# GpSimd expert loop: how register-valued semaphore waits are held before the next Pool instruction

A Trainium2 kernel in raw Bass, reviewed for correctness before it was run.

## The reference

~~~python
import functools
import jax, jax.numpy as jnp
from jax import lax
import numpy as np
D_MODEL = 1024
BATCH = 1
SEQ = 256
DEPTH = 1
DEC_BATCH = 8
DEC_SEQ = 1
PAST_LEN = 1024
PAGE_SIZE = 128
D_RNN = 1024
N_LRU_BLOCKS = 4
LRU_BLOCK = D_RNN // N_LRU_BLOCKS
CONV_W = 4
LRU_C = 8.0
HEAD_DIM = 128
HEADS_PER_GROUP = 4
GROUPS = ((128, 1), (512, 4), (2048, 16))
N_GROUPS = len(GROUPS)
N_HEADS = N_GROUPS * HEADS_PER_GROUP
QKV_W = N_HEADS * HEAD_DIM
ATT_OUT = HEADS_PER_GROUP * HEAD_DIM
ROT_DIM = HEAD_DIM // 4
ROPE_THETA = 500000.0
N_EXPERTS = 32
TOP_K = 4
D_FF = 1024
SWIGLU_LIMIT = 7.0
SWIGLU_ALPHA = 1.702
MOE_BLOCK = 128
PLE_DIM = 256
EPS = 1e-6
IN_SIZES = (D_RNN, D_RNN, QKV_W, QKV_W, QKV_W, D_MODEL, D_MODEL)
N_IN = sum(IN_SIZES)
kernel_name = 'hybrid_rglru_dilated_swa_moe_step'
def rmsnorm(x, g):
    xf = x.astype(jnp.float32)
    y = xf * lax.rsqrt(jnp.mean(xf * xf, axis=-1, keepdims=True) + EPS)
    return (y * g.astype(jnp.float32)).astype(x.dtype)
def partial_rope(x, pos):
    half = ROT_DIM // 2
    freqs = jnp.float32(ROPE_THETA) ** (-jnp.arange(half, dtype=jnp.float32) * (2.0 / ROT_DIM))
    ang = pos.astype(jnp.float32)[:, None] * freqs[None, :]
    cos = jnp.cos(ang)[None, :, None, :]
    sin = jnp.sin(ang)[None, :, None, :]
    xf = x.astype(jnp.float32)
    x1 = xf[..., :half]
    x2 = xf[..., half:ROT_DIM]
    out = jnp.concatenate([x1 * cos - x2 * sin, x2 * cos + x1 * sin, xf[..., ROT_DIM:]], axis=-1)
    return out.astype(x.dtype)
def causal_conv(x, buf, w, b):
    T = x.shape[1]
    xp = jnp.concatenate([buf.astype(x.dtype), x], axis=1)
    y = sum(xp[:, k:k + T] * w[k] for k in range(CONV_W)) + b
    return y, xp[:, -(CONV_W - 1):]
def rglru(x, h0, w_a, b_a, w_x, b_x, lam):
    xf = x.astype(jnp.float32)
    xb = xf.reshape(*xf.shape[:-1], N_LRU_BLOCKS, LRU_BLOCK)
    r = jax.nn.sigmoid(jnp.einsum('btnc,ncd->btnd', xb, w_a.astype(jnp.float32)).reshape(xf.shape) + b_a.astype(jnp.float32))
    i = jax.nn.sigmoid(jnp.einsum('btnc,ncd->btnd', xb, w_x.astype(jnp.float32)).reshape(xf.shape) + b_x.astype(jnp.float32))
    log_a = -LRU_C * r * jax.nn.softplus(-lam.astype(jnp.float32))
    a = jnp.exp(log_a)
    u = jnp.sqrt(-jnp.expm1(2.0 * log_a)) * (i * xf)
    def step(h, au):
        a_t, u_t = au
        h = a_t * h + u_t
        return h, h
    h_last, hs = lax.scan(step, h0.astype(jnp.float32), (a.transpose(1, 0, 2), u.transpose(1, 0, 2)))
    return hs.transpose(1, 0, 2).astype(x.dtype), h_last.astype(h0.dtype)
def band_dilated_attention(q, k, v, window, dil):
    B, S, H, D = q.shape
    bl = window // dil
    span = bl * dil
    s_pad = -(-S // span) * span
    nb = s_pad // span
    def blocks(t):
        t = jnp.pad(t, ((0, 0), (0, s_pad - S), (0, 0), (0, 0)))
        t = t.reshape(B, nb * bl, dil, H, D).transpose(0, 2, 1, 3, 4)
        return t.reshape(B, dil, nb, bl, H, D)
    def with_prev(t):
        prev = jnp.pad(t, ((0, 0), (0, 0), (1, 0), (0, 0), (0, 0), (0, 0)))[:, :, :nb]
        return jnp.concatenate([prev, t], axis=3)
    qb = blocks(q).astype(jnp.float32)
    k2 = with_prev(blocks(k)).astype(jnp.float32)
    v2 = with_prev(blocks(v)).astype(jnp.float32)
    s = jnp.einsum('brnqhd,brnkhd->brnhqk', qb, k2) * (HEAD_DIM ** -0.5)
    qi = jnp.arange(bl)[:, None] + bl
    kj = jnp.arange(2 * bl)[None, :]
    rel = qi - kj
    band = (rel >= 0) & (rel <= bl)
    has_prev = (jnp.arange(nb)[:, None, None] > 0) | (kj[None] >= bl)
    mask = band[None] & has_prev
    s = jnp.where(mask[None, None, :, None], s, -jnp.inf)
    lse = jax.nn.logsumexp(s, axis=-1)
    p = jnp.exp(s - lse[..., None])
    o = jnp.einsum('brnhqk,brnkhd->brnqhd', p, v2)
    o = o.reshape(B, dil, nb * bl, H, D).transpose(0, 2, 1, 3, 4).reshape(B, s_pad, H, D)[:, :S]
    lse = lse.transpose(0, 1, 2, 4, 3).reshape(B, dil, nb * bl, H).transpose(0, 2, 1, 3).reshape(B, s_pad, H)[:, :S]
    return o, lse
def gathered_dilated_attention(q, k_all, v_all, n_past, window, dil):
    T = q.shape[1]
    nk = window // dil + 1
    idx = n_past + jnp.arange(T)[:, None] - dil * jnp.arange(nk)[None, :]
    valid = idx >= 0
    idx = jnp.maximum(idx, 0)
    kg = k_all[:, idx].astype(jnp.float32)
    vg = v_all[:, idx].astype(jnp.float32)
    s = jnp.einsum('bthd,btjhd->bthj', q.astype(jnp.float32), kg) * (HEAD_DIM ** -0.5)
    s = jnp.where(valid[None, :, None, :], s, -jnp.inf)
    lse = jax.nn.logsumexp(s, axis=-1)
    p = jnp.exp(s - lse[..., None])
    o = jnp.einsum('bthj,btjhd->bthd', p, vg)
    return o, lse
def combine_groups(outs, lses, dtype):
    o = jnp.stack(outs, axis=0)
    w = jax.nn.softmax(jnp.stack(lses, axis=0), axis=0)
    att = jnp.sum(w[..., None] * o, axis=0)
    B, T = att.shape[:2]
    return att.reshape(B, T, ATT_OUT).astype(dtype)
def attend_prompt(q, k, v):
    S = q.shape[1]
    outs, lses, news = [], [], []
    for g, (window, dil) in enumerate(GROUPS):
        sl = slice(g * HEADS_PER_GROUP, (g + 1) * HEADS_PER_GROUP)
        o, lse = band_dilated_attention(q[:, :, sl], k[:, :, sl], v[:, :, sl], window, dil)
        outs.append(o)
        lses.append(lse)
        wp = min(window, S)
        news.append(jnp.stack([k[:, S - wp:, sl], v[:, S - wp:, sl]], axis=2))
    return combine_groups(outs, lses, q.dtype), news
def attend_sample(q, k, v, caches):
    outs, lses, news = [], [], []
    for g, (window, dil) in enumerate(GROUPS):
        sl = slice(g * HEADS_PER_GROUP, (g + 1) * HEADS_PER_GROUP)
        cache = caches[g]
        wb = cache.shape[1]
        k_all = jnp.concatenate([cache[:, :, 0], k[:, :, sl].astype(cache.dtype)], axis=1)
        v_all = jnp.concatenate([cache[:, :, 1], v[:, :, sl].astype(cache.dtype)], axis=1)
        o, lse = gathered_dilated_attention(q[:, :, sl], k_all, v_all, wb, window, dil)
        outs.append(o)
        lses.append(lse)
        news.append(jnp.stack([k_all[:, -wb:], v_all[:, -wb:]], axis=2))
    return combine_groups(outs, lses, q.dtype), news
def moe(x, w_router, b_router, w_gu, b_gu, w_down, b_down):
    N, D = x.shape
    logits = x.astype(jnp.float32) @ w_router.astype(jnp.float32) + b_router.astype(jnp.float32)
    top_v, top_e = lax.top_k(logits, TOP_K)
    gates = jax.nn.softmax(top_v, axis=-1)
    na = N * TOP_K
    flat_e = top_e.reshape(na)
    order = jnp.argsort(flat_e)
    sorted_e = flat_e[order]
    sorted_tok = order // TOP_K
    counts = jnp.bincount(flat_e, length=N_EXPERTS)
    padded = (counts + MOE_BLOCK - 1) // MOE_BLOCK * MOE_BLOCK
    pad_end = jnp.cumsum(padded)
    pad_start = pad_end - padded
    start = jnp.cumsum(counts) - counts
    dest = pad_start[sorted_e] + jnp.arange(na) - start[sorted_e]
    nb = -(-na // MOE_BLOCK) + N_EXPERTS
    rows = nb * MOE_BLOCK
    row_tok = jnp.full((rows,), N, jnp.int32).at[dest].set(sorted_tok.astype(jnp.int32))
    row_gate = jnp.zeros((rows,), jnp.float32).at[dest].set(gates.reshape(na)[order])
    blk_e = jnp.minimum(jnp.searchsorted(pad_end, jnp.arange(nb) * MOE_BLOCK, side='right'), N_EXPERTS - 1)
    xpad = jnp.concatenate([x, jnp.zeros((1, D), x.dtype)], axis=0)
    xb = xpad[row_tok].reshape(nb, MOE_BLOCK, D)
    def expert_rows(args):
        xblk, e = args
        gu = xblk @ w_gu[e] + b_gu[e]
        gate = jnp.minimum(gu[:, :D_FF], SWIGLU_LIMIT)
        up = jnp.clip(gu[:, D_FF:], -SWIGLU_LIMIT, SWIGLU_LIMIT)
        hmid = (up + 1.0) * (gate * jax.nn.sigmoid(SWIGLU_ALPHA * gate))
        return hmid @ w_down[e] + b_down[e]
    yb = lax.map(expert_rows, (xb, blk_e))
    y = yb.reshape(rows, D) * row_gate[:, None].astype(x.dtype)
    return jnp.zeros((N + 1, D), x.dtype).at[row_tok].add(y)[:N]
def layer(x, ple, conv_buf, h0, pos, attend, lw):
    B, T, _ = x.shape
    h = rmsnorm(x, lw['g_mix'])
    z = h @ lw['w_in']
    xr, gr, q, k, v, g_lru, g_att = jnp.split(z, np.cumsum(IN_SIZES)[:-1].tolist(), axis=-1)
    xc, conv_new = causal_conv(xr, conv_buf, lw['conv_w'], lw['conv_b'])
    yr, h_new = rglru(xc, h0, lw['w_rg_a'], lw['b_rg_a'], lw['w_rg_x'], lw['b_rg_x'], lw['lru_lambda'])
    b_lru = (yr * jax.nn.gelu(gr)) @ lw['w_br_lru']
    q = partial_rope(rmsnorm(q.reshape(B, T, N_HEADS, HEAD_DIM), lw['g_q']), pos)
    k = partial_rope(rmsnorm(k.reshape(B, T, N_HEADS, HEAD_DIM), lw['g_k']), pos)
    v = v.reshape(B, T, N_HEADS, HEAD_DIM)
    att, kv_new = attend(q, k, v)
    b_att = att @ lw['w_br_att']
    merged = jax.nn.sigmoid(g_lru) * b_lru + jax.nn.sigmoid(g_att) * b_att
    x = x + merged @ lw['w_out']
    hf = rmsnorm(x, lw['g_ffn'])
    x = x + moe(hf.reshape(B * T, D_MODEL), lw['w_router'], lw['b_router'], lw['w_gu'], lw['b_gu'], lw['w_down'], lw['b_down']).reshape(B, T, D_MODEL)
    x = x + jax.nn.sigmoid(rmsnorm(x, lw['g_ple']) @ lw['w_ple_gate']) * (ple.astype(x.dtype) @ lw['w_ple'])
    return x, kv_new, conv_new, h_new
def setup_inputs(seed: int = 0) -> dict:
    key = jax.random.key(seed)
    ks = iter(jax.random.split(key, 40))
    def nrm(shape, scale=1.0):
        return jax.random.normal(next(ks), shape, jnp.float32) * scale
    L = DEPTH
    wbs = [min(w, PAST_LEN) for w, _ in GROUPS]
    a0 = jax.random.uniform(next(ks), (L, D_RNN), jnp.float32, 0.9, 0.999)
    s0 = a0 ** (1.0 / LRU_C)
    lru_lambda = jnp.log(s0) - jnp.log1p(-s0)
    return {
        'x_prompt': nrm((BATCH, SEQ, D_MODEL)),
        'x_sample': nrm((DEC_BATCH, DEC_SEQ, D_MODEL)),
        'cache_kv_g0': nrm((L, DEC_BATCH, wbs[0], 2, HEADS_PER_GROUP, HEAD_DIM)),
        'cache_kv_g1': nrm((L, DEC_BATCH, wbs[1], 2, HEADS_PER_GROUP, HEAD_DIM)),
        'cache_kv_g2': nrm((L, DEC_BATCH, wbs[2], 2, HEADS_PER_GROUP, HEAD_DIM)),
        'state_conv': nrm((L, DEC_BATCH, CONV_W - 1, D_RNN)),
        'state_h': nrm((L, DEC_BATCH, D_RNN), 0.5),
        'p_prompt': nrm((L, BATCH, SEQ, PLE_DIM)),
        'p_sample': nrm((L, DEC_BATCH, DEC_SEQ, PLE_DIM)),
        'g_mix': 1.0 + nrm((L, D_MODEL), 0.02),
        'w_in': nrm((L, D_MODEL, N_IN), D_MODEL ** -0.5),
        'conv_w': nrm((L, CONV_W, D_RNN), CONV_W ** -0.5),
        'conv_b': nrm((L, D_RNN), 0.01),
        'w_rg_a': nrm((L, N_LRU_BLOCKS, LRU_BLOCK, LRU_BLOCK), LRU_BLOCK ** -0.5),
        'b_rg_a': nrm((L, D_RNN), 0.01),
        'w_rg_x': nrm((L, N_LRU_BLOCKS, LRU_BLOCK, LRU_BLOCK), LRU_BLOCK ** -0.5),
        'b_rg_x': nrm((L, D_RNN), 0.01),
        'lru_lambda': lru_lambda,
        'g_q': 1.0 + nrm((L, HEAD_DIM), 0.02),
        'g_k': 1.0 + nrm((L, HEAD_DIM), 0.02),
        'w_br_lru': nrm((L, D_RNN, D_MODEL), D_RNN ** -0.5),
        'w_br_att': nrm((L, ATT_OUT, D_MODEL), ATT_OUT ** -0.5),
        'w_out': nrm((L, D_MODEL, D_MODEL), D_MODEL ** -0.5),
        'g_ffn': 1.0 + nrm((L, D_MODEL), 0.02),
        'w_router': nrm((L, D_MODEL, N_EXPERTS), D_MODEL ** -0.5),
        'b_router': nrm((L, N_EXPERTS), 0.01),
        'w_gu': nrm((L, N_EXPERTS, D_MODEL, 2 * D_FF), D_MODEL ** -0.5),
        'b_gu': nrm((L, N_EXPERTS, 2 * D_FF), 0.01),
        'w_down': nrm((L, N_EXPERTS, D_FF, D_MODEL), D_FF ** -0.5),
        'b_down': nrm((L, N_EXPERTS, D_MODEL), 0.01),
        'g_ple': 1.0 + nrm((L, D_MODEL), 0.02),
        'w_ple_gate': nrm((L, D_MODEL, D_MODEL), D_MODEL ** -0.5),
        'w_ple': nrm((L, PLE_DIM, D_MODEL), PLE_DIM ** -0.5),
    }
def reference(x_prompt, x_sample, cache_kv_g0, cache_kv_g1, cache_kv_g2, state_conv, state_h, p_prompt, p_sample,
              g_mix, w_in, conv_w, conv_b, w_rg_a, b_rg_a, w_rg_x, b_rg_x, lru_lambda, g_q, g_k,
              w_br_lru, w_br_att, w_out, g_ffn, w_router, b_router, w_gu, b_gu, w_down, b_down,
              g_ple, w_ple_gate, w_ple):
    B, S, _ = x_prompt.shape
    T = x_sample.shape[1]
    pos_p = jnp.arange(S, dtype=jnp.int32)
    pos_s = PAST_LEN + jnp.arange(T, dtype=jnp.int32)
    xp, xs = x_prompt, x_sample
    kvp = [[], [], []]
    kvs = [[], [], []]
    conv_p, h_p, conv_s, h_s = [], [], [], []
    for l in range(DEPTH):
        lw = dict(g_mix=g_mix[l], w_in=w_in[l], conv_w=conv_w[l], conv_b=conv_b[l], w_rg_a=w_rg_a[l],
                  b_rg_a=b_rg_a[l], w_rg_x=w_rg_x[l], b_rg_x=b_rg_x[l], lru_lambda=lru_lambda[l],
                  g_q=g_q[l], g_k=g_k[l], w_br_lru=w_br_lru[l], w_br_att=w_br_att[l], w_out=w_out[l],
                  g_ffn=g_ffn[l], w_router=w_router[l], b_router=b_router[l], w_gu=w_gu[l], b_gu=b_gu[l],
                  w_down=w_down[l], b_down=b_down[l], g_ple=g_ple[l], w_ple_gate=w_ple_gate[l], w_ple=w_ple[l])
        conv0 = jnp.zeros((B, CONV_W - 1, D_RNN), xp.dtype)
        h0 = jnp.zeros((B, D_RNN), xp.dtype)
        xp, kv_new_p, cp, hp = layer(xp, p_prompt[l], conv0, h0, pos_p, attend_prompt, lw)
        caches = (cache_kv_g0[l], cache_kv_g1[l], cache_kv_g2[l])
        xs, kv_new_s, cs, hs = layer(xs, p_sample[l], state_conv[l], state_h[l], pos_s,
                                     functools.partial(attend_sample, caches=caches), lw)
        for g in range(N_GROUPS):
            kvp[g].append(kv_new_p[g])
            kvs[g].append(kv_new_s[g])
        conv_p.append(cp)
        h_p.append(hp)
        conv_s.append(cs)
        h_s.append(hs)
    return (xp, xs,
            jnp.stack(kvp[0]), jnp.stack(kvp[1]), jnp.stack(kvp[2]), jnp.stack(conv_p), jnp.stack(h_p),
            jnp.stack(kvs[0]), jnp.stack(kvs[1]), jnp.stack(kvs[2]), jnp.stack(conv_s), jnp.stack(h_s))
_drawn_inputs = setup_inputs
def setup_inputs(seed=0):
    import zlib
    import numpy as np
    out = dict(_drawn_inputs(seed))
    spreads = {}
    factors = {'g_mix': 2.785,
     'b_rg_a': 26.754,
     'b_rg_x': 22.699,
     'g_q': 4.609,
     'g_k': 4.121,
     'b_gu': 8.0,
     'b_down': 31.106,
     'g_ple': 200.0,
     'g_ffn': 2.685}
    for name, (base, spread) in spreads.items():
        noise = np.random.default_rng([zlib.crc32(name.encode()), seed]).standard_normal(out[name].shape)
        drawn = base * np.exp(spread * noise) if base else spread * noise
        out[name] = __import__('jax').numpy.asarray(drawn.astype(out[name].dtype))
    for name, factor in factors.items():
        out[name] = (out[name] * factor).astype(out[name].dtype)
    return out
~~~

## The kernel before

This version passed the check below.

Parts that the change does not touch are left out, as marked.

~~~python
from contextlib import ExitStack
from types import SimpleNamespace
import concourse.bass as bass
from concourse import mybir
P = 128
D = 1024
KT = D // P
NP, NS = 256, 8
T = NP + NS
HD = 128
HPG = 4
NG = 3
NHEAD = NG * HPG
E = 32
TOPK = 4
NFEAT = 43
BLK = [(0, 128), (128, 128), (256, NS)]
WB = (128, 512, 1024)
DIL = (1, 4, 16)
SKEYS = (128, 128, 64)
CH = 512
NPIECE = 17
LOOP_A = 8
ZQ, ZK, ZX, ZGR, ZV, ZGL, ZGA = 0, 12, 24, 32, 40, 52, 60
NZ = 68
SCALE = HD ** -0.5
LIMIT, ALPHA, LRU_C = 7.0, 1.702, 8.0
FW, FCB, FBA, FBX, FLAM, FGM, FGF, FGP, FSC, FSH = 0, 4, 5, 6, 7, 8, 9, 10, 11, 35
C_ID, C_ONE, C_TRI, C_MASK0, C_MASK1 = 0, 128, 256, 384, 768
C_IOTA, C_EOFF, C_ETAB, C_TOK, C_VALID, C_EPS, NCST = 1536, 1568, 1600, 1632, 1635, 1638, 1640
CAP = 128
TK_OUT = (0, 32, 80, 128, 176)
VT_OUT = 80
NCHUNK = 3
ROWS = NCHUNK * E * CAP
ALU = mybir.AluOpType
ACT = mybir.ActivationFunctionType
AX = mybir.AxisListType.X
F32 = mybir.dt.float32
I32 = mybir.dt.int32
U32 = mybir.dt.uint32
SEMS = """sq_ok ss_sum rms_ok h_ok v_in cst_in x_in rope_in win0 win1 win2 win3 z_done z_evac sq_qk qkn_mm qkn_ev
qk_normed rot_in roped conv_done conv_out wrg_in gate_mm gate_ev kt0_in kt1_in kt2_in ss_mm ss_ev ss_prod
ss_rows sp_exp sp_ready st_mm st_ev sd_ready sb_mm sb_ev spv_mm satt tk_mm tk_ev tk_out vt_out h_out at_sc
at_s at_nm at_e at_p at_t at_pt at_pv at_ev nsp lru_l lru_th lru_e lru_c lru_s lru_a lru_y lru_yg gelu_z sig_z
wba_in wbl_in wout_in ba_mm ba_ev bl_mm bl_ev merged wo_mm wo_ev res_in wr_in lg_mm ht_mm ht_ev ht_out rk_mm
rt_exp oh_ready rt_ready tab_z tab_put tab_in cnt_ready xg_in idx_ok brow_in bc0 bc1 bcd g0_mm u0_mm g1_mm
u1_mm d0_mm d1_mm w0 w1 w2 w3 w4 w5 t_mm t_cp gmin sig h0_ok h1_ok ps0_rd ps1_rd y_ev y_out yk0_in yk1_in
yk2_in moe_ok mt_mm mt_ev wpg_in wpl_in pg_mm pg_ev pl_mm pl_ev y_ok out_done kv_copy dve act o_w o_idx o_x
o_b o_bc o_st o_t o_tc o_gu o_g o_sig o_h o_d o_y o_yk o_add o_dve""".split()
def build(nc, a):
    with ExitStack() as ctx:
        def sb(name, shape, dt=F32):
            return ctx.enter_context(nc.sbuf_tensor(name, shape, dt))
        S = SimpleNamespace(**{n: ctx.enter_context(nc.semaphore(n)) for n in SEMS})
        PS = ctx.enter_context(nc.psum_tensor("PS", [P, 8, CH], F32))
        ring = sb("ring", [P, 6, 4096])
        Zb = sb("Zb", [P, NZ * T])
        Z = Zb[:, :].rearrange("p (n t) -> p n t", t=T)
        cst = sb("cst", [P, NCST])
        feat = sb("feat", [P, KT, NFEAT])
        gqk = sb("gqk", [P, 2])
        hT = sb("hT", [P, KT, T])
        xc = sb("xc", [P, KT, T])
        lt = sb("lt", [P, KT, T])
        attT = sb("attT", [P, HPG, T])
        rope = attT[0:32, 0:2, :]
        rstd = sb("rstd", [P, T])
        sm = sb("sm", [P, 64])
        nsp = sb("nsp", [P, 6, KT])
        sct = sb("sct", [P, 96])
        prod = sb("prod", [P, 96])
        srow = sb("srow", [32, 324])
        sdiag = sb("sdiag", [32, 3, 32])
        sptt = sb("sptt", [P, 96])
        brt = sb("brt", [1, E])
        W2 = ring[:, 4:6, :].rearrange("p a n -> p (a n)")
        sq_qk = W2[:, 0:24 * T]
        rot = W2[0:32, 0:24 * T].rearrange("p (n t) -> p n t", t=T)
        vtok = W2[:, 0:3072].rearrange("p (b n) -> p b n", b=2)
        sS = W2[:, 3072:4608].rearrange("p (b n) -> p b n", b=2)
        sPT = W2[:, 4608:6144].rearrange("p (b n) -> p b n", b=2)
        stage = W2[:, 6144:7680]
        wrg = ring[:, 1, :].rearrange("p (a n c d) -> p a n c d", a=2, n=4, c=2)
        kts = [ring[:, 2, :].rearrange("p (s k) -> p s k", s=32), ring[:, 3, :].rearrange("p (s k) -> p s k", s=32),
               ring[:, 0, 0:2048].rearrange("p (s k) -> p s k", s=32)]
        vts = [ring[:, s, :].rearrange("p (b n) -> p b n", b=NS) for s in (1, 2, 3)]
        wba = ring[:, 0, :].rearrange("p (k n) -> p k n", k=4)
        wbl = [ring[:, s, :].rearrange("p (k n) -> p k n", k=4) for s in (1, 2)]
        wout = [ring[:, s, :].rearrange("p (k n) -> p k n", k=4) for s in (3, 0)]
        pos = [0]
        def zb(shape, dt=None):
            n = 1
            for s in shape[1:]:
                n *= s
            v = Zb[0:shape[0], pos[0]:pos[0] + n]
            pos[0] += n
            if dt is not None:
                v = v.bitcast(dt)
            return v if len(shape) == 2 else v.rearrange("p (a n) -> p a n", a=shape[1])
        xg = zb([P, D])
        xgT = [zb([P, KT, P]) for _ in range(2)]
        hm = zb([P, D])
        hmT = zb([P, KT, P])
        sg, ss_, su = zb([P, CH]), zb([P, CH]), zb([P, CH])
        yb = zb([P, D])
        brow = zb([1, 3 * D])
        bg0, bg1, bd = zb([P, 2, CH]), zb([P, 2, CH]), zb([P, D])
        logit = zb([P, 3, E])
        oh = [zb([P, 3, E]) for _ in range(TOPK)]
        route = zb([P, 3, E])
        rtmp, rtab, rrow = zb([P, 3, E]), zb([P, 3, E]), zb([P, 3, E])
        mx, mxi, mif = zb([P, 3, 8]), zb([P, 3, 8], U32), zb([P, 3, 8])
        ge, gs = zb([P, 3, TOPK]), zb([P, 3])
        drow, dtab = zb([P, 3, TOPK]), zb([P, 3, TOPK])
        irow, itab = zb([P, 3 * TOPK], I32), zb([P, 3 * TOPK], I32)
        over, drow2, ge2 = zb([P, 3, TOPK]), zb([P, 3, TOPK]), zb([P, 3, TOPK])
        irow2 = zb([P, 3 * TOPK], I32)
        cmax, most = zb([1, 1]), zb([1, 1], I32)
        tokid = zb([P, 3], I32)
        tab = zb([P, NCHUNK * E], I32)
        idxc = zb([P, 1], I32)
        assert pos[0] <= NZ * T, pos[0]
        hstage = xg
        wr = hm[:, 0:KT * E].rearrange("p (k n) -> p k n", k=KT)
        yk = ring[:, 0:3, :].rearrange("p a n -> p (a n)").rearrange("p (k n) -> p k n", k=12)
        acc = ring[:, 3, 0:3072].rearrange("p (b n) -> p b n", b=3)
        wpg = [ring[:, s, :].rearrange("p (k n) -> p k n", k=4) for s in (4, 5)]
        wpl = bg0
        wpl = Zb[:, 0:2048].rearrange("p (k n) -> p k n", k=2)
        pT = Zb[:, 2048:2048 + 2 * T].rearrange("p (k t) -> p k t", k=2)
        sgp = Zb[:, 4096:4096 + KT * T].rearrange("p (k t) -> p k t", k=KT)
        NOVER = (NCHUNK - 1) * E
        def overflow(eng):
            return eng.If(eng.value_load(most, min_val=0, max_val=T) > CAP)
        ident = cst[:, C_ID:C_ID + P]
        ones = cst[:, C_ONE:C_ONE + P]
        tri = cst[:, C_TRI:C_TRI + P]
        eps = cst[:, C_EPS:C_EPS + 1]
        def fv(c):
            return feat[:, :, c:c + 1].to_broadcast([P, KT, T])
        def over_tiles(v, n=KT):
            return v.unsqueeze(1).to_broadcast([v.shape[0], n, v.shape[-1]])
        hrow = nc.dram_tensor("hrow", (T, D), F32).ap()
        tabd = nc.dram_tensor("tabd", (P, NCHUNK * E), I32).ap()
        yrow2 = nc.dram_tensor("yrow2", ((NCHUNK - 1) * E * CAP, D), F32).ap()
        yrow = nc.dram_tensor("yrow", (E * CAP, D), F32).ap()
        block = ctx.enter_context(nc.Block())
        @block.sync
        def _(sp):
            xT0 = Z[:, ZGL:ZGL + KT, :]
            sp.dma_start(cst[:, :], a["cst"]).then_inc(S.cst_in, 16)
            sp.dma_start(xT0, a["xT"]).then_inc(S.x_in, 16)
            sp.dma_start(feat[:, :, :], a["feat"]).then_inc(S.x_in, 16)
            def win(piece, slot):
                return sp.dma_start(ring[:, slot, :], a["win"][piece].rearrange("p k n -> p (k n)"))
            wins = (S.win0, S.win1, S.win2, S.win3)
            for s in range(4):
                win(s, s).then_inc(wins[s], 16)
            sp.dma_start(rope, a["rope"]).then_inc(S.rope_in, 16)
            sp.dma_start(gqk[:, :], a["gqk"]).then_inc(S.rope_in, 16)
            with sp.Fori(1, 4) as i:
                for s in range(4):
                    sp.wait_ge(S.z_done, 16 * i + 4 * s - 12)
                    win(4 * i + s, s).then_inc(wins[s], 16)
            sp.wait_ge(S.z_done, 4 * 13)
            win(16, 0).then_inc(S.win0, 16)
            sp.wait_ge(S.z_done, 4 * 14)
            sp.dma_start(ring[:, 1, :], a["wrg"]).then_inc(S.wrg_in, 16)
            sp.wait_ge(S.z_done, 4 * 15)
            sp.dma_start(kts[0], a["kt0"]).then_inc(S.kt0_in, 16)
            sp.wait_ge(S.z_done, 4 * 16)
            sp.dma_start(kts[1], a["kt1"]).then_inc(S.kt1_in, 16)
            sp.wait_ge(S.z_done, NZ)
            sp.dma_start(kts[2], a["kt2"]).then_inc(S.kt2_in, 16)
            sp.wait_ge(S.gate_mm, 16)
            sp.dma_start(brt[:, :], a["b_router"]).then_inc(S.wr_in, 16)
            def cached_v(g, sem):
                n = SKEYS[g]
                src = a[f"cache{g}"].rearrange("b (k r) n -> k b r n", r=DIL[g])[:, :, 0, CH:2 * CH]
                sp.dma_start(vts[g][0:n, :, :], src).then_inc(sem, 16)
            cached_v(0, S.v_in)
            sp.wait_ge(S.ss_mm, 1)
            cached_v(1, S.v_in)
            cached_v(2, S.v_in)
            def half(w, k0, view, sem):
                sp.dma_start(view, w[k0 * P:(k0 + 4) * P, :].rearrange("(k p) n -> p k n", p=P)).then_inc(sem, 16)
            half(a["w_br_att"], 0, wba, S.wba_in)
            sp.wait_ge(S.spv_mm, 1)
            half(a["w_br_lru"], 0, wbl[0], S.wbl_in)
            half(a["w_br_lru"], 4, wbl[1], S.wbl_in)
            half(a["w_out"], 0, wout[0], S.wout_in)
            sp.wait_ge(S.ba_mm, KT)
            half(a["w_out"], 4, wout[1], S.wout_in)
            def gu(e, c, h):
                return a["w_gu"][e].rearrange("(k p) n -> p k n", p=P)[:, :, c * D + h * CH:c * D + h * CH + CH]
            def dn(e, h):
                return a["w_down"][e][h * CH:(h + 1) * CH, :].rearrange("(k p) n -> p k n", p=P)
            def r8(s):
                return ring[:, s, :].rearrange("p (k n) -> p k n", k=8)
            def r4(s):
                return ring[:, s, :].rearrange("p (k n) -> p k n", k=4)
            full = (S.w0, S.w1, S.w2, S.w3, S.w4, S.w5)
            used = (S.g0_mm, S.u0_mm, S.g1_mm, S.u1_mm, S.d0_mm, S.d1_mm)
            sp.wait_ge(S.at_pv, 8)
            sp.wait_ge(S.tk_out, TK_OUT[4])
            sp.wait_ge(S.vt_out, VT_OUT)
            sp.dma_start(wr[:, :, :], a["w_router"].rearrange("(k p) n -> p k n", p=P)).then_inc(S.wr_in, 16)
            sp.dma_start(r4(4), dn(0, 0)).then_inc(S.w4, 16)
            sp.dma_start(r4(5), dn(0, 1)).then_inc(S.w5, 16)
            sp.wait_ge(S.bl_mm, KT)
            sp.dma_start(r8(1), gu(0, 1, 0)).then_inc(S.w1, 16)
            sp.dma_start(r8(2), gu(0, 0, 1)).then_inc(S.w2, 16)
            sp.wait_ge(S.wo_mm, KT)
            sp.dma_start(r8(0), gu(0, 0, 0)).then_inc(S.w0, 16)
            sp.dma_start(r8(3), gu(0, 1, 1)).then_inc(S.w3, 16)
            with sp.Fori(1, E) as e:
                for s in range(6):
                    sp.wait_ge(used[s], e)
                    if s < 4:
                        sp.dma_start(r8(s), gu(e, s % 2, s // 2)).then_inc(full[s], 16)
                    else:
                        sp.dma_start(r4(s), dn(e, s - 4)).then_inc(full[s], 16)
            sp.wait_ge(S.cnt_ready, 1)
            with overflow(sp):
                for s in range(6):
                    sp.wait_ge(used[s], E)
                for c in range(NCHUNK - 1):
                    with sp.Fori(0, E) as e:
                        sp.wait_ge(S.o_y, e + c * E + 1)
                        for s in range(4):
                            sp.dma_start(r8(s), gu(e, s % 2, s // 2)).then_inc(S.o_w, 16)
                        for s in range(2):
                            sp.dma_start(r4(4 + s), dn(e, s)).then_inc(S.o_w, 16)
                sp.wait_ge(S.o_y, NOVER + 1)
            sp.wait_ge(S.d0_mm, E)
            half(a["w_ple_gate"], 0, wpg[0], S.wpg_in)
            sp.wait_ge(S.d1_mm, E)
            half(a["w_ple_gate"], 4, wpg[1], S.wpg_in)
            sp.wait_ge(S.t_mm, 5 + 4 * (E - 2) + 3)
            sp.dma_start(wpl, a["w_ple"].rearrange("(k p) n -> p k n", p=P)).then_inc(S.wpl_in, 16)
            sp.dma_start(pT, a["pT"]).then_inc(S.wpl_in, 16)
            sp.wait_ge(S.y_ok, 1)
            sp.dma_start(a["yT"], sgp).then_inc(S.out_done, 16)
            sp.wait_ge(S.out_done, 16)
            sp.wait_ge(S.kv_copy, 16 * (NS + 1) * NG)
            sp.wait_ge(S.conv_out, 48)
            sp.wait_ge(S.h_out, 32)
        @block.tensor
        def _(pe):
            mm = nc.tensor.matmul
            def sum_sq(src, nth):
                pe.wait_ge(S.sq_ok, nth)
                for k in range(KT):
                    last = mm(PS[:, 4, 0:T], ones, src[:, k, :], start=(k == 0), stop=(k == KT - 1))
                last.then_inc(S.ss_sum, 1)
            pe.wait_ge(S.cst_in, 16)
            sum_sq(hT, 1)
            pe.wait_ge(S.h_ok, 1)
            wins = (S.win0, S.win1, S.win2, S.win3)
            def z_piece(piece, slot, fill, first=False):
                w = ring[:, slot, :].rearrange("p (k n) -> p k n", k=KT)
                pe.wait_ge(wins[slot], fill)
# ... lines 264 to 434 left out
            STATIC = [0]
# ... lines 436 to 493 left out
            pe.wait_ge(S.ht_ev, 3)
            pe.wait_ge(S.cnt_ready, 1)
            pe.wait_ge(S.xg_in, 16)
            tr(None, xg, 0)
# ... lines 498 to 552 left out
        def _(act):
            A = nc.scalar.activation
# ... lines 555 to 702 left out
        def _(v):
            TT, TS, STT = nc.vector.tensor_tensor, nc.vector.tensor_scalar, nc.vector.scalar_tensor_tensor
# ... lines 705 to 722 left out
            X = Z[:, ZX:ZX + KT, :]
# ... lines 724 to 783 left out
            def mask_max(it):
                h, qb = it // 2, it % 2
                n = 3 * P * (qb + 1)
                m = cst[:, C_MASK1:C_MASK1 + n] if qb else cst[:, C_MASK0:C_MASK0 + n]
                v.wait_ge(S.at_sc, it + 1)
                if it >= 2:
# ... lines 790 to 856 left out
            TT(ge[:, :, :], mx[:, :, 0:TOPK], mx[:, :, 0:1].to_broadcast([P, 3, TOPK]), ALU.subtract).then_inc(S.rt_exp, 1)
            iota = cst[:, C_IOTA:C_IOTA + E].unsqueeze(1).to_broadcast([P, 3, E])
            valid = cst[:, C_VALID:C_VALID + 3].unsqueeze(2).to_broadcast([P, 3, E])
            for k in range(TOPK):
                link(TT(oh[k], iota, mif[:, :, k:k + 1].to_broadcast([P, 3, E]), ALU.is_equal))
# ... lines 862 to 875 left out
            link(STT(rtab, rtmp, float(E), rtab, ALU.mult, ALU.add))
            link(TT(rrow, rrow, cst[:, C_EOFF:C_EOFF + E].unsqueeze(1).to_broadcast([P, 3, E]), ALU.add))
            link(TT(rtab, rtab, iota, ALU.add))
            for src, dst in ((rrow, drow), (rtab, dtab)):
# ... lines 880 to 888 left out
            link(nc.vector.tensor_copy(itab, dtab.rearrange("p a n -> p (a n)")))
            nc.vector.tensor_copy(tokid, cst[:, C_TOK:C_TOK + 3]).then_inc(S.rt_ready, 1)
            v.wait_ge(S.rt_exp, 2)
            link(nc.vector.tensor_reduce(gs, ge, AX, ALU.add))
            link(nc.vector.reciprocal(gs, gs))
            link(TT(ge, ge, gs.unsqueeze(2).to_broadcast([P, 3, TOPK]), ALU.mult))
            link(TT(ge2, ge, over, ALU.mult))
            TT(ge, ge, ge2, ALU.subtract).then_inc(S.cnt_ready, 1)
            def half_act(e, n, gb, ub, bias, bias_at, bias_n, bank, hcol, rd, hok, hfree, before):
                if before is not None:
# ... lines 899 to 927 left out
            act0(1, 5)
            y_out(0, first=True)
            act1(1, 5)
            act0(2, 9)
            y_out(1)
            start = done[0]
            with v.Fori(0, E - 4) as i:
                done[0] = start + i * per
                act1(i + 2, 4 * i + 9)
                act0(i + 3, 4 * i + 13)
                y_out(i + 2)
            done[0] = start + (E - 4) * per
            act1(E - 2, 5 + 4 * (E - 3))
            act0(E - 1, 5 + 4 * (E - 2))
            y_out(E - 2)
            act1(E - 1, 5 + 4 * (E - 2))
            y_out(E - 1)
            with overflow(v):
                v.wait_ge(S.y_ev, E)
                v.wait_ge(S.h1_ok, E)
                TS(sm[:, 26:27], ones[:, 0:1], 0.0, None, ALU.mult).then_inc(S.o_y, 1)
                with v.Fori(0, NOVER) as n:
                    olinks = [0]
                    def olink(ins):
                        ins.then_inc(S.o_dve, 1)
                        olinks[0] += 1
                        v.wait_ge(S.o_dve, 8 * n + olinks[0])
                    v.wait_ge(S.o_bc, 3 * (n + 1))
                    v.wait_ge(S.o_gu, n + 1)
                    for h, bias in enumerate((bg0, bg1)):
                        olink(TT(sg, PS[:, 2 * h, :], bias[:, 0, :], ALU.add))
                        TS(sg, sg, LIMIT, None, ALU.min).then_inc(S.o_g, 1)
                        olink(TT(su, PS[:, 2 * h + 1, :], bias[:, 1, :], ALU.add))
                        olink(TS(su, su, LIMIT, -LIMIT, ALU.min, ALU.max))
                        v.wait_ge(S.o_sig, 2 * n + h + 1)
                        olink(TT(sg, sg, ss_, ALU.mult))
                        ins = STT(hm[:, h * CH:(h + 1) * CH], su, 1.0, sg, ALU.add, ALU.mult)
                        ins.then_inc(S.o_h, 1)
                        v.wait_ge(S.o_h, 2 * n + h + 1)
                    v.wait_ge(S.o_d, n + 1)
                    TT(yb, PS[:, 4:6, :].rearrange("p a n -> p (a n)"), bd, ALU.add).then_inc(S.o_y, 1)
            for b in range(3):
                nt = BLK[b][1]
                v.wait_ge((S.yk0_in, S.yk1_in, S.yk2_in)[b], 16 * TOPK)
                for k in range(TOPK):
                    src = yk[0:nt, b * TOPK + k, :]
                    if k == 0:
                        link(TS(acc[0:nt, b, :], src, ge[0:nt, b, 0:1], None, ALU.mult))
                    else:
                        ins = STT(acc[0:nt, b, :], src, ge[0:nt, b, k:k + 1], acc[0:nt, b, :], ALU.mult, ALU.add)
                        if k < TOPK - 1:
                            link(ins)
                ins.then_inc(S.moe_ok, 1)
            with overflow(v):
                v.wait_ge(S.moe_ok, 3)
                v.wait_ge(S.o_yk, 16 * 3 * TOPK)
                start = 8 * NOVER
                for b in range(3):
                    nt = BLK[b][1]
                    for k in range(TOPK):
                        ins = STT(acc[0:nt, b, :], yk[0:nt, b * TOPK + k, :], ge2[0:nt, b, k:k + 1], acc[0:nt, b, :],
                                  ALU.mult, ALU.add)
                        if b < 2 or k < TOPK - 1:
                            start += 1
                            ins.then_inc(S.o_dve, 1)
                            v.wait_ge(S.o_dve, start)
                ins.then_inc(S.o_add, 1)
            for b, (t0, nt) in enumerate(BLK):
                v.wait_ge(S.mt_mm, b + 1)
                q = 4 * (b % 2)
                ps = PS[:, q:q + 2, :].rearrange("p a n -> p (a n)").rearrange("p (k n) -> p k n", k=KT)[:, :, 0:nt]
                TT(xc[:, :, t0:t0 + nt], xc[:, :, t0:t0 + nt], ps, ALU.add).then_inc(S.mt_ev, 1)
            v.wait_ge(S.mt_ev, 3)
            TT(lt[:, :, :], xc[:, :, :], xc[:, :, :], ALU.mult).then_inc(S.sq_ok, 1)
            normed(3, xc[:, :, :], FGP)
            for m in range(KT):
                v.wait_ge(S.pg_ev, m + 1)
                v.wait_ge(S.pl_mm, m + 1)
                TT(sgp[:, m, :], sgp[:, m, :], PS[:, 4 + m % 4, 0:T], ALU.mult).then_inc(S.pl_ev, 1)
            v.wait_ge(S.pl_ev, KT)
            TT(sgp, sgp, xc[:, :, :], ALU.add).then_inc(S.y_ok, 1)
        @block.gpsimd
        def _(po):
            po.wait_ge(S.h_ok, 1)
            for g in range(NG):
                n = (WB[g] - 1) // 16 * 16
                src, dst = a[f"cache{g}"], a[f"kvs{g}"]
                with po.Fori(0, NS) as b:
                    po.dma_start(dst[b, 0:n, :].rearrange("(q r) n -> q (r n)", q=16),
                                 src[b, 1:n + 1, :].rearrange("(q r) n -> q (r n)", q=16)).then_inc(S.kv_copy, 16)
                po.dma_start(dst[:, n:WB[g] - 1, :].rearrange("b r n -> r b n"),
                             src[:, n + 1:WB[g], :].rearrange("b r n -> r b n")).then_inc(S.kv_copy, 16)
            po.dma_start(tabd, a["zeros"]).then_inc(S.tab_z, 16)
            po.wait_ge(S.z_evac, ZX + KT)
            po.wait_ge(S.x_in, 32)
            po.dma_start(a["convp"], Z[:, ZX:ZX + KT, NP - 3:NP]).then_inc(S.conv_out, 16)
            po.dma_start(a["convs"][:, :, 0:2 * NS], feat[:, :, FSC + NS:FSC + 3 * NS]).then_inc(S.conv_out, 16)
            po.dma_start(a["convs"][:, :, 2 * NS:3 * NS], Z[:, ZX:ZX + KT, NP:T]).then_inc(S.conv_out, 16)
            po.wait_ge(S.qk_normed, 1)
            po.dma_start(rot[0:16, :, :], Z[16:32, 0:24, :]).then_inc(S.rot_in, 16)
            po.dma_start(rot[16:32, :, :], Z[0:16, 0:24, :]).then_inc(S.rot_in, 16)
            for kv in range(2):
                for b, (t0, nt) in enumerate(BLK):
                    direct = kv == 1 and b < 2
                    po.wait_ge(S.tk_ev, 9 * kv + 3 * b + 3)
                    for g in range(NG):
                        src = vtok[:, b % 2, g * CH:(g + 1) * CH] if direct else stage[0:nt, g * CH:(g + 1) * CH]
                        if b == 2:
                            dst = a[f"kvs{g}"][:, WB[g] - 1, kv * CH:(kv + 1) * CH]
                        elif g == 0:
                            if b == 0:
                                continue
                            dst = a["kvp0"][:, kv * CH:(kv + 1) * CH]
                        else:
                            dst = a[f"kvp{g}"][t0:t0 + nt, kv * CH:(kv + 1) * CH]
                        po.dma_start(dst, src).then_inc(S.vt_out if direct else S.tk_out, 16)
            po.wait_ge(S.lru_y, 1)
            po.dma_start(a["hp"], lt[:, :, NP - 1:NP], allow_slow_non_contiguous=True).then_inc(S.h_out, 16)
            po.dma_start(a["hs"], lt[:, :, NP:T]).then_inc(S.h_out, 16)
            po.wait_ge(S.lru_yg, 1)
            po.dma_start(xc[:, :, :], a["xT"]).then_inc(S.res_in, 16)
            for b, (t0, nt) in enumerate(BLK):
                po.wait_ge(S.ht_ev, b + 1)
                po.dma_start(hrow[t0:t0 + nt, :], hstage[0:nt, :]).then_inc(S.ht_out, 16)
            po.wait_ge(S.rt_ready, 1)
            po.wait_ge(S.tab_z, 16)
            for b, (t0, nt) in enumerate(BLK):
                for k in range(TOPK):
                    c = b * TOPK + k
                    po.indirect_dma_start(tabd.rearrange("p (n o) -> (p n) o", o=1),
                                          bass.IndirectOffsetOnAxis(ap=itab[0:nt, c:c + 1], axis=0),
                                          tokid[0:nt, b:b + 1], None).then_inc(S.tab_put, 16)
            po.wait_ge(S.tab_put, 16 * 3 * TOPK)
            po.dma_start(tab, tabd).then_inc(S.tab_in, 16)
            po.wait_ge(S.tab_in, 16)
            po.wait_ge(S.ht_out, 48)
            po.wait_ge(S.cnt_ready, 1)
            def held(sem, n):
                po.wait_ge(sem, n)
                if not isinstance(n, int):
                    po.wait_ge(S.cnt_ready, 1)
            def gather(e, done):
                if done is not None:
                    held(S.xg_in, 16 * done)
                nc.gpsimd.tensor_copy(idxc, tab[:, e:e + 1] if isinstance(e, int) else tab[:, bass.ds(e, 1)])\
                    .then_inc(S.idx_ok, 1)
                held(S.idx_ok, e + 1)
                po.indirect_dma_start(xg, None, hrow, bass.IndirectOffsetOnAxis(ap=idxc, axis=0)).then_inc(S.xg_in, 16)
            def biases(e):
                po.dma_start(brow, a["bcat"][e]).then_inc(S.brow_in, 16)
                held(S.brow_in, 16 * (e + 1))
            def spread(dst, at, n, sem):
                nc.gpsimd.partition_broadcast(dst, brow[:, at:at + n]).then_inc(sem, 1)
            def flat(v):
                return v.rearrange("p a n -> p (a n)")
            def step(e, last=False):
                held(S.bcd, e)
                biases(e)
                held(S.ps0_rd, e)
                spread(flat(bg0), 0, D, S.bc0)
                if not last:
                    held(S.t_mm, 4 * e)
                    gather(e + 1, e + 1)
                held(S.ps1_rd, e)
                spread(flat(bg1), D, D, S.bc1)
                held(S.y_ev, e)
                po.dma_start(yrow[bass.ds((e - 1) * CAP, CAP), :], yb).then_inc(S.y_out, 16)
                spread(bd, 2 * D, D, S.bcd)
            gather(0, None)
            biases(0)
            spread(flat(bg0), 0, D, S.bc0)
            spread(flat(bg1), D, D, S.bc1)
            spread(bd, 2 * D, D, S.bcd)
            held(S.t_mm, 2)
            gather(1, 1)
            with po.Fori(1, E - 1) as e:
                step(e)
            step(E - 1, last=True)
            held(S.y_ev, E)
            po.dma_start(yrow[(E - 1) * CAP:E * CAP, :], yb).then_inc(S.y_out, 16)
            held(S.y_out, 16 * E)
            held(S.d1_mm, E)
            with overflow(po):
                for c in range(NCHUNK - 1):
                    with po.Fori(0, E) as e:
                        n = e + c * E
                        held(S.o_y, n + 1)
                        nc.gpsimd.tensor_copy(idxc, tab[:, bass.ds(n + E, 1)]).then_inc(S.o_idx, 1)
                        held(S.o_idx, n + 1)
                        po.indirect_dma_start(xg, None, hrow, bass.IndirectOffsetOnAxis(ap=idxc, axis=0)).then_inc(S.o_x, 16)
                        po.dma_start(brow, a["bcat"][e]).then_inc(S.o_b, 16)
                        held(S.o_b, 16 * (n + 1))
                        spread(flat(bg0), 0, D, S.o_bc)
                        spread(flat(bg1), D, D, S.o_bc)
                        spread(bd, 2 * D, D, S.o_bc)
                        held(S.o_x, 16 * (n + 1))
                        held(S.o_y, n + 2)
                        po.dma_start(yrow2[bass.ds(n * CAP, CAP), :], yb).then_inc(S.o_st, 16)
                        held(S.o_st, 16 * (n + 1))
            for b, (t0, nt) in enumerate(BLK):
                for k in range(TOPK):
                    c = b * TOPK + k
                    po.indirect_dma_start(yk[0:nt, c, :], None, yrow,
                                          bass.IndirectOffsetOnAxis(ap=irow[0:nt, c:c + 1], axis=0)).then_inc((S.yk0_in, S.yk1_in, S.yk2_in)[b], 16)
            with overflow(po):
                held(S.moe_ok, 3)
                for b, (t0, nt) in enumerate(BLK):
                    for k in range(TOPK):
                        c = b * TOPK + k
                        po.indirect_dma_start(yk[0:nt, c, :], None, yrow2,
                                              bass.IndirectOffsetOnAxis(ap=irow2[0:nt, c:c + 1], axis=0)).then_inc(S.o_yk, 16)
_OUTS = [("yT", (P, KT, T)), ("kvp0", (1, 1, 128, 2, HPG, HD)), ("kvp1", (1, 1, NP, 2, HPG, HD)),
         ("kvp2", (1, 1, NP, 2, HPG, HD)), ("convp", (P, KT, 3)), ("hp", (P, KT, 1)),
         ("kvs0", (1, NS, WB[0], 2, HPG, HD)), ("kvs1", (1, NS, WB[1], 2, HPG, HD)),
         ("kvs2", (1, NS, WB[2], 2, HPG, HD)), ("convs", (P, KT, 3 * NS)), ("hs", (P, KT, NS))]
def constants():
    import numpy as np
    c = np.zeros((P, NCST), np.float32)
    p = np.arange(P)
    c[:, C_ID:C_ID + P] = np.eye(P)
    c[:, C_ONE:C_ONE + P] = 1
    c[:, C_TRI:C_TRI + P] = p[:, None] < p[None, :]
    for qb, at in ((0, C_MASK0), (1, C_MASK1)):
        n = P * (qb + 1)
        rel = (qb * P + p)[:, None] - np.arange(n)[None, :]
        for g in range(NG):
            ok = (rel >= 0) & (rel % DIL[g] == 0) & (rel <= (128, 512, 2048)[g])
            c[:, at + g * n:at + (g + 1) * n] = np.where(ok, 0, -1e30)
    c[:, C_IOTA:C_IOTA + E] = np.arange(E)
    c[:, C_EOFF:C_EOFF + E] = np.arange(E) * CAP
    for b, (t0, nt) in enumerate(BLK):
        c[:, C_TOK + b] = t0 + p
        c[:, C_VALID + b] = p < nt
    c[:, C_EPS] = 1e-6
    half = HD // 8
    freqs = np.float32(500000.0) ** (-np.arange(half, dtype=np.float32) * np.float32(2.0 / (2 * half)))
    where = np.concatenate([np.arange(NP), np.full(NS, 1024)]).astype(np.float32)
    ang = (where[None, :] * freqs.astype(np.float32)[:, None]).astype(np.float32).astype(np.float64)
    cos, sin = np.cos(ang), np.sin(ang)
    rope = np.stack([np.concatenate([cos, cos]), np.concatenate([-sin, sin])], 1).astype(np.float32)
    return c, np.ascontiguousarray(rope)
def layout(i):
    import numpy as np
    i = {k: np.asarray(v) for k, v in i.items()}
    cst, rope = constants()
    def cols(v):
        v = np.moveaxis(v.reshape(-1, KT, P), 0, -1)
        return np.ascontiguousarray(v.transpose(1, 0, 2))
    order = [4, 5, 6, 7, 8, 9, 0, 1, 2, 3, 10, 11, 12, 13, 14, 15, 16]
    win = i["w_in"][0].reshape(KT, P, NPIECE, CH).transpose(2, 1, 0, 3)[order]
    sc = i["state_conv"][0].transpose(1, 0, 2).reshape(3 * NS, D)
    feat = np.concatenate([i["conv_w"][0], i["conv_b"], i["b_rg_a"], i["b_rg_x"], i["lru_lambda"], i["g_mix"],
                           i["g_ffn"], i["g_ple"], sc, i["state_h"][0]], 0)
    wrg = np.stack([i["w_rg_a"][0], i["w_rg_x"][0]]).reshape(2, 4, 2, P, 256).transpose(3, 0, 1, 2, 4)
    out = dict(
        cst=cst, rope=rope, zeros=np.zeros((P, NCHUNK * E), np.int32), feat=cols(feat),
        xT=cols(np.concatenate([i["x_prompt"][0], i["x_sample"][:, 0]], 0)),
        win=np.ascontiguousarray(win), gqk=np.ascontiguousarray(np.concatenate([i["g_q"], i["g_k"]], 0).T),
        wrg=np.ascontiguousarray(wrg.reshape(P, 4096)),
        w_router=i["w_router"][0], b_router=i["b_router"], w_br_lru=i["w_br_lru"][0], w_br_att=i["w_br_att"][0],
        w_out=i["w_out"][0], w_gu=i["w_gu"][0], w_down=i["w_down"][0], w_ple_gate=i["w_ple_gate"][0],
        w_ple=i["w_ple"][0])
    for g in range(NG):
        c = i[f"cache_kv_g{g}"][0]
        out[f"cache{g}"] = c.reshape(NS, WB[g], 2 * CH)
        out[f"kt{g}"] = np.ascontiguousarray(c[:, ::DIL[g], 0].transpose(3, 0, 2, 1)).reshape(P, -1)
    pp = np.concatenate([i["p_prompt"][0, 0], i["p_sample"][0, :, 0]], 0)
    out["pT"] = np.ascontiguousarray(pp.reshape(T, 2, P).transpose(2, 1, 0))
    b = i["b_gu"][0].reshape(E, 2, 2, CH).transpose(0, 2, 1, 3).reshape(E, 2 * D)
    out["bcat"] = np.concatenate([b, i["b_down"][0]], 1).reshape(E, 1, 3 * D)
    return out
def program(nc, arrays):
    a = {}
    for n, v in arrays.items():
        a[n] = nc.dram_tensor("in_" + n, v.shape, mybir.dt.from_np(v.dtype), kind="ExternalInput").ap()
    for n, s in _OUTS:
        ap = nc.dram_tensor("out_" + n, s, F32, kind="ExternalOutput").ap()
        if n.startswith("kvp"):
            ap = ap.rearrange("l o s c h d -> (l o s) (c h d)")
        elif n.startswith("kvs"):
            ap = ap.rearrange("l b s c h d -> (l b) s (c h d)")
# ... lines 1209 to 1232 left out
~~~

## The change

Inside the GpSimd loops the `held` helper waits on a semaphore whose target depends on the loop register. It then places one more Pool instruction, so that the register-valued wait does not sit directly in front of a DMA or a `partition_broadcast`. The change replaces the second, always-true wait on `cnt_ready` with a tiny `tensor_tensor` add that carries the wait. Its result goes to a new one-element scratch, `carrier`, which nothing reads.

~~~diff
--- before.py
+++ after.py
@@ -119,8 +119,9 @@
         cmax, most = zb([1, 1]), zb([1, 1], I32)
         tokid = zb([P, 3], I32)
         tab = zb([P, NCHUNK * E], I32)
         idxc = zb([P, 1], I32)
+        carrier = zb([1, 1], F32)
         assert pos[0] <= NZ * T, pos[0]
         hstage = xg
         wr = hm[:, 0:KT * E].rearrange("p (k n) -> p k n", k=KT)
         yk = ring[:, 0:3, :].rearrange("p a n -> p (a n)").rearrange("p (k n) -> p k n", k=12)
@@ -1064,9 +1065,9 @@
             po.wait_ge(S.cnt_ready, 1)
             def held(sem, n):
                 po.wait_ge(sem, n)
                 if not isinstance(n, int):
-                    po.wait_ge(S.cnt_ready, 1)
+                    nc.gpsimd.tensor_tensor(carrier, cst[0:1, C_TOK:C_TOK + 1], cst[0:1, C_TOK:C_TOK + 1], op=ALU.add)
             def gather(e, done):
                 if done is not None:
                     held(S.xg_in, 16 * done)
                 nc.gpsimd.tensor_copy(idxc, tab[:, e:e + 1] if isinstance(e, int) else tab[:, bass.ds(e, 1)])\
~~~

## The check

The check is the build for the chip, then a run in the instruction-level simulator with its race detector on. The run must end, and the outputs must be finite and agree with the reference within bounds. The ways it can end:

A. it passes
B. a data race: two accesses to the same memory (SBUF, PSUM or DRAM) that nothing orders, a PSUM bank conflict among them
C. a semaphore race: a wait that different increments can meet, or an increment or clear that is not ordered with a wait and can change what the wait sees
D. deadlock or hang: instructions wait on each other for ever, whether the build finds the cycle, the simulator stops, or the run times out
E. NaN or inf turns up in an output or on the way
F. wrong values: finite, but they differ from the reference by more than the check allows
G. a read of memory that was never written or still holds another tile's data, or an access out of bounds
H. the build refuses the kernel: no space, an operand or instruction that the hardware rules do not allow, or a check of the builder such as low-precision accumulation
I. the chip stops the program with an error

## The review, before the run

**Space and aliasing.** The `zb` sizes sum to 14,973 columns through `idxc`, so `carrier` takes column 14,973 and `pos` ends at 14,974. The limit is `NZ * T` = 68 * 264 = 17,952. Safe.

The column lies in Z index 56, inside the `ZGL` group, whose earlier uses are the initial `xT0` and the LRU gate. The first register-valued `held` comes after Pool's `po.wait_ge(S.cnt_ready, 1)`, and DVE raises that after routing. The neighbouring `idxc` already relies on the same order. At the tail, `wpl`, `pT` and `sgp` end at column 4096 + 2112 = 6208, so they never reach `carrier`.

**Operands.** All three operands are [1,1] fp32 on partition 0, with no PSUM. `cst` arrives by DMA under `cst_in`. PE waits for that at its start, and Pool reaches it through `h_ok` and `cnt_ready`. The value read is token 0, so the sum is 0 + 0 and finite. Nothing is uninitialised.

**Semaphore counts.** `carrier` has no `then_inc`, and the removed wait was already satisfied, so no target moves. `bcd`, `brow_in`, `ps0_rd`, `t_mm`, `xg_in`, `idx_ok`, `ps1_rd` and `y_ev` keep their counts in every trip. No new wait cycle appears.

**Does the hold still hold?** `po.wait_ge(sem, n)` stays in front of `carrier`, and the DMA or broadcast follows it in Pool's stream. In program order the guarded access still comes after the wait. If the build puts the register wait on the add itself, the next Pool instruction depends on Pool running in order. That is a smaller doubt. DVE already issues engine instructions after register-valued waits, as with `o_dve`, so a refusal at build looks unlikely.

**WAW on `carrier`.** This is the place that deserves the least trust. Each `held` with a register target writes the same four bytes, and no semaphore ever records that a write has finished. One trip of `step(e)` in `po.Fori(1, E - 1)` makes eight such writes:

- `bcd`, `brow_in` and `ps0_rd`
- `t_mm`, `xg_in` and `idx_ok` (the last two inside `gather`)
- `ps1_rd` and `y_ev`

With 30 trips that is 240 writes. Between the `brow_in` and `ps0_rd` holds there is no instruction other than the next wait. That wait is on a DVE increment, which says nothing about the earlier Pool add. The same holds between `t_mm` and `xg_in`. No later wait covers the first write, so only the issue order of one engine separates the two.

The Trainium skill's GPSIMD Engine Reference says consecutive Pool instructions are not a barrier between cores, and that completion gates only what waits on the instruction's semaphore. All these writes fall on partition 0 and hence on one core, so silicon would probably keep them in order. A detector that orders accesses by observed completion would not.

The rest of the visible kernel treats same-engine overlaps on DVE and Pool as needing a wait. `link` and `olink` follow dependent DVE operations. DVE also waits on its own `o_h` after the STT that reads `sg` and `su`, before `sg` is overwritten for the second half. That is a pure same-engine WAR. On Pool, `idxc` is rewritten only after `idx_ok` and `xg_in` have been observed, and `bg0`, `bg1` and `bd` only after consumer semaphores. The new scratch is the one buffer in view that is rewritten with no such chain.

**Numerics.** No output depends on `carrier`, so values do not move. If program order on one engine is enough for the detector, the version passes.

Chances: A 0.34, B 0.50, C 0.02, D 0.03, E 0.01, F 0.02, G 0.01, H 0.06, I 0.01.

Forecast: B

## The result

The version failed with a data race.

~~~text
RaceCondition: Single-core race (core 0)
WRITE(Zb) without proper synchronization with prior op WRITE(Zb) which is Pool instruction #83, but this WRITE is only synchronized with Pool instructions through #80.
Prior Instruction I-3821 :  PL TensorTensor wait:S[bcd]>=R[Pool_Pool___fori_3815_i_snap_3818] out=[dt.float32@Zb_set+14973:[[17952, 1], [1, 1]]] in=[dt.float32@cst_set+1632:[[1640, 1], [1, 1]], dt.float32@cst_set+1632:[[1640, 1], [1, 1]]] op=AluOpType.add 
Current Instruction I-3832 :  PL TensorTensor wait:S[brow_in]>=R[Pool_tmp_3829] out=[dt.float32@Zb_set+14973:[[17952, 1], [1, 1]]] in=[dt.float32@cst_set+1632:[[1640, 1], [1, 1]], dt.float32@cst_set+1632:[[1640, 1], [1, 1]]] op=AluOpType.add 
~~~

## The repair

A later version passed the same check. Against the failing version:

~~~diff
--- before.py
+++ after.py
@@ -114,19 +114,18 @@
         ge, gs = zb([P, 3, TOPK]), zb([P, 3])
         drow, dtab = zb([P, 3, TOPK]), zb([P, 3, TOPK])
         irow, itab = zb([P, 3 * TOPK], I32), zb([P, 3 * TOPK], I32)
         over, drow2, ge2 = zb([P, 3, TOPK]), zb([P, 3, TOPK]), zb([P, 3, TOPK])
         irow2 = zb([P, 3 * TOPK], I32)
         cmax, most = zb([1, 1]), zb([1, 1], I32)
         tokid = zb([P, 3], I32)
         tab = zb([P, NCHUNK * E], I32)
         idxc = zb([P, 1], I32)
-        carrier = zb([1, 1], F32)
         assert pos[0] <= NZ * T, pos[0]
         hstage = xg
         wr = hm[:, 0:KT * E].rearrange("p (k n) -> p k n", k=KT)
         yk = ring[:, 0:3, :].rearrange("p a n -> p (a n)").rearrange("p (k n) -> p k n", k=12)
         acc = ring[:, 3, 0:3072].rearrange("p (b n) -> p b n", b=3)
         wpg = [ring[:, s, :].rearrange("p (k n) -> p k n", k=4) for s in (4, 5)]
         wpl = bg0
         wpl = Zb[:, 0:2048].rearrange("p (k n) -> p k n", k=2)
         pT = Zb[:, 2048:2048 + 2 * T].rearrange("p (k t) -> p k t", k=2)
@@ -1057,22 +1056,24 @@
                     c = b * TOPK + k
                     po.indirect_dma_start(tabd.rearrange("p (n o) -> (p n) o", o=1),
                                           bass.IndirectOffsetOnAxis(ap=itab[0:nt, c:c + 1], axis=0),
                                           tokid[0:nt, b:b + 1], None).then_inc(S.tab_put, 16)
             po.wait_ge(S.tab_put, 16 * 3 * TOPK)
             po.dma_start(tab, tabd).then_inc(S.tab_in, 16)
             po.wait_ge(S.tab_in, 16)
             po.wait_ge(S.ht_out, 48)
             po.wait_ge(S.cnt_ready, 1)
+            carrier = po.alloc_register("carrier")
+            po.reg_mov(carrier, 0)
             def held(sem, n):
                 po.wait_ge(sem, n)
                 if not isinstance(n, int):
-                    nc.gpsimd.tensor_tensor(carrier, cst[0:1, C_TOK:C_TOK + 1], cst[0:1, C_TOK:C_TOK + 1], op=ALU.add)
+                    po.reg_add(carrier, carrier, 1)
             def gather(e, done):
                 if done is not None:
                     held(S.xg_in, 16 * done)
                 nc.gpsimd.tensor_copy(idxc, tab[:, e:e + 1] if isinstance(e, int) else tab[:, bass.ds(e, 1)])\
                     .then_inc(S.idx_ok, 1)
                 held(S.idx_ok, e + 1)
                 po.indirect_dma_start(xg, None, hrow, bass.IndirectOffsetOnAxis(ap=idxc, axis=0)).then_inc(S.xg_in, 16)
             def biases(e):
                 po.dma_start(brow, a["bcat"][e]).then_inc(S.brow_in, 16)
~~~

## Which parts matter

Each of these was run through the same check:

- the repair without its part at lines 123 to 123 (from `carrier = zb([1, 1], F32)`) of the failing version: passed the check

## Why

**The fault.** The changed line in `held` writes SBUF each time the target is a register:

`nc.gpsimd.tensor_tensor(carrier, cst[0:1, C_TOK:C_TOK + 1], cst[0:1, C_TOK:C_TOK + 1], op=ALU.add)`

Every call writes the same element of `Zb`, column 14973, and the add has no `then_inc`. Nothing can wait on its completion directly. The line it replaced, `po.wait_ge(S.cnt_ready, 1)`, wrote no memory.

**Order of events.** The calls before the loop, such as `held(S.t_mm, 2)` and those inside `gather(1, 1)`, have integer targets and issue no add. The first register target comes in `with po.Fori(1, E - 1) as e:`, where `step(e)` begins with `held(S.bcd, e)`. That issues the first add, which is the prior instruction in the message, with `wait:S[bcd]`.

`biases(e)` comes next. It starts the `brow` DMA and calls `held(S.brow_in, 16 * (e + 1))`, which issues the second add, the current instruction, with `wait:S[brow_in]`. Counted out in code order, these are the first two `carrier` writes, both in the first trip.

Both listed instructions carry their own wait, so the build folded the register-valued wait into the add. The second add waits only on a DMA's completion. That shows the DMA has finished, but the detector does not take it as showing that the earlier Pool add has finished. The latest Pool instruction covered is #80, while the first add is #83. Two writes to the same bytes are left with only Pool issue order between them, and the detector does not accept that.

Some later pairs appear to be ordered. After the `xg_in` hold, `gather` issues a `tensor_copy` with `then_inc(S.idx_ok, 1)`, and the next hold waits for it. "Through #80" suggests that observing one Pool instruction covers the earlier ones too. No such increment lies between the `bcd` and `brow_in` holds, nor between `brow_in` and `ps0_rd`.

**The repair.** `po.alloc_register("carrier")`, `po.reg_mov(carrier, 0)` and `po.reg_add(carrier, carrier, 1)` turn the separator into a register operation. An instruction still follows each register-valued wait, but no SBUF bytes are written, so there is no write to order. This removes the conflicting access itself rather than hiding it from the check.

Removing the line `carrier = zb([1, 1], F32)` has nothing to do with the cure. The repair with that allocation left in passed, because inside the Pool block `carrier` is a new local name, bound to the register before `held` is called. The three register lines were not run separately.

The kernel before the change also passed, so putting back the wait on `cnt_ready` is a known alternative. Giving the adds a semaphore increment and waiting for it before the next add should also order the writes, though inside the loop that wait would itself have a register-valued target; that is not run.

**Not settled.** Which instruction is #80 is not shown. Nor is it shown what would go wrong if `held` had no second instruction at all, or whether the wait is folded into `reg_add` in the repaired build.

## On a chip

Probably only the checker objects. By the code, every add writes the same value (token 0 plus token 0) to one element that nothing reads, so the order of the writes cannot change a result. The Trainium skill's GPSIMD Engine Reference places the missing order between different Q7 cores, whereas these writes all fall on partition 0 and so on one core; no chip run is shown.

## The review in hindsight

The review chose the right letter for the right reason. The deciding step was to ask what records the completion of each `carrier` write, and to compare it with `idxc`, `link` and `o_h`, where completion is observed before reuse. Its column count of 14,973 agrees with the address in the message.

One statement is loose, and one is right but names another pair than the message. "no semaphore ever records that a write has finished" goes too far: the `idx_ok` increment on the later `tensor_copy` appears to cover the earlier adds, by the message's "through" wording. "Between the `brow_in` and `ps0_rd` holds there is no instruction other than the next wait" is true of the code but picks a later pair. The first pair in the trip is `bcd` then `brow_in`, with the `brow` DMA between them. The same test applies there: does the second wait observe a Pool compute instruction issued at or after the first add? It observes only a DMA.

## What to carry to other kernels

When a dummy Pool or DVE instruction is added to carry a wait or fill a gap, treat its output as a real buffer: list each write to it and find the wait or explicit drain that shows the previous write finished. A wait on a DMA's semaphore did not count here as completion of an earlier compute instruction on the engine that issued the DMA. Scratch that nobody reads can still fail the race check on write after write. A separator that writes no memory, such as a register operation or an already satisfied wait, passed in this kernel.
